# A change to a kernel

A Trainium2 kernel in Tile. Each change is traced through the code before it is run; then its result is given, and at the end why.

## The inputs

From the reference program:

~~~python
D_MODEL = 1024
BATCH = 1
SEQ = 512
DEPTH = 1
DEC_BATCH = 1
DEC_SEQ = 1024
PAST_LEN = 128
HEAD_DIM = 64
N_Q_HEADS = 8
N_KV_HEADS = 2
GROUP = N_Q_HEADS // N_KV_HEADS
ATTN_W = N_Q_HEADS * HEAD_DIM
KV_W = N_KV_HEADS * HEAD_DIM
POOL_WINDOWS = (2, 4, 8, 16)
POOL_CH = 128
POOL_W = POOL_CH * len(POOL_WINDOWS)
MIX_W = ATTN_W + POOL_W
IN_W = ATTN_W + 2 * KV_W + POOL_W
D_FF = 4 * D_MODEL
PLE_DIM = 256
GRID_W = 64
ROPE_THETA = 10000.0
ROPE_PAIRS = HEAD_DIM // 4
Q_BLOCK = 128
EPS = 1e-6
kernel_name = "hybrid_gqa_pool_encoder"
_drawn_inputs = setup_inputs
def setup_inputs(seed: int = 0) -> dict:
    key = jax.random.key(seed)
    ks = jax.random.split(key, 20)
    f32 = jnp.float32
    def nrm(k, shape, scale):
        return jax.random.normal(k, shape, f32) * scale
    def gain(k, shape):
        return 1.0 + 0.05 * jax.random.normal(k, shape, f32)
    return {
        "x_prompt": nrm(ks[0], (BATCH, SEQ, D_MODEL), 1.0),
        "x_sample": nrm(ks[1], (DEC_BATCH, DEC_SEQ, D_MODEL), 1.0),
        "p_prompt": nrm(ks[2], (DEPTH, BATCH, SEQ, PLE_DIM), 1.0),
        "p_sample": nrm(ks[3], (DEPTH, DEC_BATCH, DEC_SEQ, PLE_DIM), 1.0),
        "norm_mix_g": gain(ks[4], (DEPTH, D_MODEL)),
        "w_in": nrm(ks[5], (DEPTH, D_MODEL, IN_W), D_MODEL ** -0.5),
        "q_norm_g": gain(ks[6], (DEPTH, HEAD_DIM)),
        "k_norm_g": gain(ks[7], (DEPTH, HEAD_DIM)),
        "w_pool": nrm(ks[8], (DEPTH, len(POOL_WINDOWS), POOL_CH, POOL_CH), POOL_CH ** -0.5),
        "pool_scale": gain(ks[9], (DEPTH, POOL_W)),
        "w_out": nrm(ks[10], (DEPTH, MIX_W, D_MODEL), MIX_W ** -0.5),
        "norm_mlp_g": gain(ks[11], (DEPTH, D_MODEL)),
        "w_up": nrm(ks[12], (DEPTH, D_MODEL, D_FF), D_MODEL ** -0.5),
        "w_down": nrm(ks[13], (DEPTH, D_FF, D_MODEL), D_FF ** -0.5),
        "norm_ple_g": gain(ks[14], (DEPTH, D_MODEL)),
        "w_ple_gate": nrm(ks[15], (DEPTH, D_MODEL, D_MODEL), D_MODEL ** -0.5),
        "w_ple_proj": nrm(ks[16], (DEPTH, PLE_DIM, D_MODEL), PLE_DIM ** -0.5),
        "final_norm_g": gain(ks[17], (D_MODEL,)),
    }
def setup_inputs(seed=0):
    import zlib
    import numpy as np
    out = dict(_drawn_inputs(seed))
    spreads = {}
    factors = {'q_norm_g': 8.0, 'k_norm_g': 8.0, 'norm_ple_g': 24.969}
    for name, (base, spread) in spreads.items():
        noise = np.random.default_rng([zlib.crc32(name.encode()), seed]).standard_normal(out[name].shape)
        drawn = base * np.exp(spread * noise) if base else spread * noise
        out[name] = __import__('jax').numpy.asarray(drawn.astype(out[name].dtype))
    for name, factor in factors.items():
        out[name] = (out[name] * factor).astype(out[name].dtype)
    return out
~~~

## The kernel

This version passes the check below.

~~~python
import math
from collections import deque
from contextlib import ExitStack
import concourse.bass as bass
import concourse.tile as tile
from concourse import mybir
from concourse._compat import with_exitstack
F32 = mybir.dt.float32
F32R = mybir.dt.float32r
AF = mybir.ActivationFunctionType
ALU = mybir.AluOpType
AX = mybir.AxisListType
PSUM = bass.MemoryType.PSUM
DRAM = bass.MemoryType.DRAM
NOSYNC = mybir.DependencyInfo(mybir.DependencyClass.NoSync, mybir.DependencyReason.DATA)
P = 128
D = 1024
KD = D // P
EPS = 1e-6
NQ, NKV, HD = 8, 2, 64
NH = NQ + NKV
WINDOWS = (2, 4, 8, 16)
PAD = 8
SEQS = ((0, 8), (8, 4))
NT = 12
NF = 32
CH = 512
SLOT = 2 * (CH + 2 * PAD)
NSLOT = 49
@with_exitstack
def encoder_layer(ctx, tc, xT, xn, pT, w1, w2, w_pool, w_out, w_up, w_down, w_gate, w_proj,
                  g_mix, g_ple, g_mlp, g_fin, q_g, k_g, p_scale, cs, edge, ident, y_prompt, y_sample):
    nc = tc.nc
    ve, sc, gp, sy = nc.vector, nc.scalar, nc.gpsimd, nc.sync
    last_pe = [None]
    class pe:
        @staticmethod
        def matmul(*a, **k):
            last_pe[0] = nc.tensor.matmul(*a, **k).ins
        @staticmethod
        def transpose(*a, **k):
            last_pe[0] = nc.tensor.transpose(*a, **k).ins
    def load(dst, src, eng=None):
        ins = (eng or sy).dma_start(dst, src).ins
        if last_pe[0] is not None:
            tc.add_manual_dep(ins, last_pe[0].name, NOSYNC, reason="load not before its turn")
    def as32(ap):
        return ap.bitcast(F32)
    const = ctx.enter_context(tc.tile_pool(name="const", bufs=1))
    small = ctx.enter_context(tc.tile_pool(name="small", bufs=4))
    slots = ctx.enter_context(tc.tile_pool(name="slots", bufs=NSLOT))
    dram = ctx.enter_context(tc.tile_pool(name="dram", bufs=1, space=DRAM))
    pst = ctx.enter_context(tc.tile_pool(name="pst", bufs=2, space=PSUM))
    ctx.enter_context(tc.manual_schedule(engines={mybir.EngineType.PE}))
    def slot(shape, dt, name):
        n = math.prod(shape[1:])
        full = slots.tile([P, SLOT], dt, tag="s", name=name)
        v = full[:, 0:n]
        if len(shape) == 3:
            v = v.rearrange("p (a b) -> p a b", a=shape[1])
        elif len(shape) == 4:
            v = v.rearrange("p (a b c) -> p a b c", a=shape[1], b=shape[2])
        return v
    def tp_ps(name):
        return pst.tile([P, CH], F32, tag="tp", name=name)
    def psum_tags(**tags):
        pool = tc.alloc_tile_pool(name="ps_" + "_".join(tags), bufs=1, space=PSUM, reuse_waits="tile")
        def get(tag, name):
            return pool.tile([P, tags[tag][0] * CH], F32, tag=tag, name=name, bufs=tags[tag][1])
        return get, pool.release
    mhalf = const.tile([P, NH], F32, name="mhalf")
    gp.memset(mhalf, -0.5)
    def rstd_of(ss, eps, name, n=1):
        r = small.tile([P, NH], F32, tag="rstd", name=name, bufs=6)
        gp.tensor_scalar(r[:, :n], ss[:, :n], eps, None, op0=ALU.add)
        gp.tensor_tensor(r[:, :n], r[:, :n], mhalf[:, :n], op=ALU.pow)
        return r
    def three(a, b):
        return ((a[0], b[0]), (a[0], b[1]), (a[1], b[0]))
    qs_d = [dram.tile([P, NQ * P], F32, name=f"qs_d{t}") for t in range(NT)]
    yT_d = [[dram.tile([P, 4, CH], F32, name=f"yT_d{c}_{i}") for i in range(2)] for c in range(3)]
    ps, ps_free = psum_tags(z=(3, 2))
    xt, W1, W2 = {}, {}, {}
    def load_x(t):
        raw = slot([P, KD, P], F32, f"xt{t}")
        load(raw, xT[t])
        nat = slot([P, D], F32, f"xn{t}")
        load(nat, xn[t * P:(t + 1) * P, :])
        return raw, nat
    def split_x(t, raw, nat):
        hi = slot([P, KD, P], F32R, f"xh{t}")
        lo = slot([P, KD, P], F32R, f"xl{t}")
        sc.copy(hi, raw)
        gp.tensor_tensor(lo, raw, as32(hi), op=ALU.subtract)
        ss = small.tile([P, 1], F32, tag="ss", name=f"ssx{t}")
        sc.activation(nat, nat, AF.Square, scale=1.0 / math.sqrt(D), accum_out=ss)
        xt[t] = ((hi, lo), rstd_of(ss, EPS, f"rx{t}"))
    x0 = load_x(0)
    gmix_sb = const.tile([P, KD], F32, name="gmix_sb")
    load(gmix_sb, g_mix)
    w2raw = {}
    def load_w(k):
        raw = slot([P, D], F32, f"w1r{k}")
        load(raw, w1[k])
        if k % 2 == 0:
            w2raw[k // 2] = slot([P, 2, 256], F32, f"w2r{k}")
            load(w2raw[k // 2], w2[k // 2])
            w2t = slot([P, 2, 2, 256], F32R, f"w2_{k}")
            W2[k], W2[k + 1] = [[w2t[:, b, i] for i in range(2)] for b in range(2)]
        W1[k] = [slot([P, D], F32R, f"w1_{k}_{i}") for i in range(2)]
        g = gmix_sb[:, k:k + 1]
        for r, W in ((raw, W1[k]), (w2raw[k // 2][:, k % 2], W2[k])):
            sc.activation(W[0], r, AF.Copy, scale=g)
            ve.scalar_tensor_tensor(W[1], r, g, as32(W[0]), op0=ALU.mult, op1=ALU.subtract)
    load_w(0)
    split_x(0, *x0)
    x1 = load_x(1)
    load_w(1)
    split_x(1, *x1)
    for k in range(2, KD):
        load_w(k)
    x2 = load_x(2)
    id_sb = const.tile([P, P], F32, name="id_sb")
    load(id_sb, ident)
    gple_sb = const.tile([P, KD], F32, name="gple_sb")
    load(gple_sb, g_ple)
    psc_sb = const.tile([P, 4], F32, name="psc_sb")
    load(psc_sb, p_scale)
    edge_sb = const.tile([P, 4, 2 * PAD], F32, name="edge_sb")
    load(edge_sb, edge)
    csr = slot([P, 2, 8, 32], F32, "csr")
    load(csr, cs)
    tab = {}
    for nm, g in (("q", q_g), ("k", k_g)):
        graw = small.tile([P, HD], F32, tag="graw", name=f"g{nm}", bufs=2)
        load(graw, g)
        if nm == "k":
            gp.tensor_scalar(graw, graw, 8.0, None, op0=ALU.mult)
        tb = slot([P, 2, 8, HD], F32, f"tab{nm}")
        for i in range(2):
            gp.tensor_tensor(
                tb[:, i].rearrange("p a (b c) -> p a b c", b=2),
                graw.rearrange("p (b c) -> p b c", b=2).unsqueeze(1).to_broadcast([P, 8, 2, 32]),
                csr[:, i].unsqueeze(2).to_broadcast([P, 8, 2, 32]), op=ALU.mult)
            tab[nm, i] = tb[:, i]
    def transpose4(dst, src):
        for i in range(4):
            pe.transpose(dst[:, i * P:(i + 1) * P], src[:, i * P:(i + 1) * P], id_sb)
    zs = {}
    def mm_k(t, k):
        if k == 0:
            zs[t] = ps("z", f"z{t}")
        z = zs[t]
        for i, (x_, w_) in enumerate(((0, 0), (0, 1), (1, 0))):
            st, sp = (k == 0 and i == 0), (k == KD - 1 and i == 2)
            x = xt[t][0][x_][:, k, :]
            pe.matmul(z[:, 0:512], x, W1[k][w_][:, 0:512], start=st, stop=sp)
            pe.matmul(z[:, 512:1024], x, W1[k][w_][:, 512:1024], start=st, stop=sp)
            pe.matmul(z[:, 1024:1280], x, W2[k][w_], start=st, stop=sp)
    ks, vs, uT = {}, {}, {}
    def start_chunk(c):
        ks[c] = [slot([P, NKV, CH], F32R, f"ks{c}_{i}") for i in range(2)]
        vs[c] = slot([P, 4, NKV, P], F32R, f"vs{c}")
    def start_u(c):
        two = [slot([P, 2, CH + 2 * PAD], F32, f"uT{c}{i}") for i in range(2)]
        uT[c] = two
        for i in range(2):
            if c != 1:
                gp.memset(two[i][:, :, 0:PAD], 0.0)
            if c != 0:
                gp.memset(two[i][:, :, PAD + CH:], 0.0)
    ev = {}
    def evac(t, s):
        j = t - SEQS[s][0]
        c, b = t // 4, t % 4
        z = zs.pop(t)
        r = xt.pop(t)[1][:, 0:1]
        s1 = slot([P, D], F32, f"ea{t}")
        s2 = slot([P, D], F32, f"eb{t}")
        qz = s1[:, 0:NH * HD].rearrange("p (h d) -> p h d", h=NH)
        kd = s1[:, NH * HD:NH * HD + 256].rearrange("p (g e d) -> p g e d", g=NKV, e=2)
        un, qd = s2[:, 0:512], s2[:, 512:1024].rearrange("p (h d) -> p h d", h=NQ)
        sc.activation(un, z[:, 768:1280], AF.Copy, scale=r)
        sc.activation(s1[:, 0:NH * HD], z[:, 0:NH * HD], AF.Copy, scale=r)
        vsrc = z[:, 640:768].rearrange("p (g d) -> p g d", g=NKV)
        sc.activation(vs[c][:, b, :, 0:HD], vsrc, AF.Copy, scale=r)
        ve.scalar_tensor_tensor(vs[c][:, b, :, HD:P], vsrc, r, as32(vs[c][:, b, :, 0:HD]),
                                op0=ALU.mult, op1=ALU.subtract)
        a = slot([P, NH, HD], F32, f"ra{t}")
        ve.tensor_tensor(a, qz, qz, op=ALU.mult)
        hs = small.tile([P, NH], F32, tag="hs", name=f"hs{t}", bufs=2)
        ve.tensor_reduce(hs, a, axis=AX.X, op=ALU.add)
        hr = rstd_of(hs, HD * EPS, f"hr{t}", NH)
        ve.tensor_tensor(qz, qz, hr.unsqueeze(2).to_broadcast([P, NH, HD]), op=ALU.mult)
        for dst, i in ((a, 0), (qz, 1)):
            ve.tensor_tensor(dst[:, 0:NQ], qz[:, 0:NQ],
                             tab["q", i][:, j, :].unsqueeze(1).to_broadcast([P, NQ, HD]), op=ALU.mult)
            ve.tensor_tensor(dst[:, NQ:NH], qz[:, NQ:NH],
                             tab["k", i][:, j, :].unsqueeze(1).to_broadcast([P, NKV, HD]), op=ALU.mult)
        ve.tensor_tensor(qd[:, :, 0:32], a[:, 0:NQ, 0:32], qz[:, 0:NQ, 32:64], op=ALU.subtract)
        ve.tensor_tensor(qd[:, :, 32:64], a[:, 0:NQ, 32:64], qz[:, 0:NQ, 0:32], op=ALU.add)
        def dup(ap):
            return ap.unsqueeze(2).to_broadcast([P, NKV, 2, 32])
        ve.tensor_tensor(kd[:, :, :, 0:32], dup(a[:, NQ:NH, 0:32]), dup(qz[:, NQ:NH, 32:64]), op=ALU.subtract)
        ve.tensor_tensor(kd[:, :, :, 32:64], dup(a[:, NQ:NH, 32:64]), dup(qz[:, NQ:NH, 0:32]), op=ALU.add)
        ev[t] = (un, s2[:, 512:1024], s1[:, NH * HD:NH * HD + 256])
    def turn_u(t):
        c, b = t // 4, t % 4
        if c not in uT:
            start_u(c)
        up = tp_ps(f"up{t}")
        transpose4(up, ev[t][0])
        upv = up.rearrange("p (i g t) -> p i g t", i=2, g=2)
        if t == 3:
            start_u(1)
        for i in range(2):
            sc.copy(uT[c][i][:, :, PAD + b * P:PAD + (b + 1) * P], upv[:, i])
            if t == 3:
                sc.copy(uT[1][i][:, :, 0:PAD], upv[:, i, :, P - PAD:P])
            if t == 4:
                sc.copy(uT[0][i][:, :, PAD + CH:], upv[:, i, :, 0:PAD])
    def turn_qk(t):
        c, b = t // 4, t % 4
        _, qd, kd = ev.pop(t)
        qp = tp_ps(f"qp{t}")
        transpose4(qp, qd)
        kp = tp_ps(f"kp{t}")
        for i in range(NKV):
            pe.transpose(kp[:, i * P:(i + 1) * P], kd[:, i * P:(i + 1) * P], id_sb)
        qs = slot([P, 4, 2, P], F32R, f"qs{t}")
        qpv = qp.rearrange("p (i t) -> p i t", i=4)
        for e in range(2):
            h0, l0 = (0, HD) if e == 0 else (HD, 0)
            sc.copy(qs[h0:h0 + HD, :, e, :], qpv[h0:h0 + HD])
            ve.tensor_tensor(qs[l0:l0 + HD, :, e, :], qpv[h0:h0 + HD], as32(qs[h0:h0 + HD, :, e, :]),
                             op=ALU.subtract)
        sy.dma_start(qs_d[t], as32(qs).rearrange("p i e t -> p (i e t)"))
        kpv = kp[:, 0:NKV * P].rearrange("p (g t) -> p g t", g=NKV)
        kh, kl = ks[c]
        sc.copy(kh[:, :, b * P:(b + 1) * P], kpv)
        ve.tensor_tensor(kl[:, :, b * P:(b + 1) * P], kpv, as32(kh[:, :, b * P:(b + 1) * P]), op=ALU.subtract)
    wpt = slot([P, 2, 4 * P], F32R, "wp")
    wp = [wpt[:, i].rearrange("p (a b) -> p a b", a=4) for i in range(2)]
    wpr = slot([P, 4, P], F32, "wpr")
    load(wpr, w_pool)
    sc.copy(wp[0], wpr)
    gp.tensor_tensor(wp[1], wpr, as32(wp[0]), op=ALU.subtract)
    def pool_window(c, g):
        w, W_ = WINDOWS[g], CH + 2 * PAD
        src = uT[c][g // 2][:, g % 2]
        ab = slot([P, 2, W_], F32, f"win{c}{g}")
        cur, oth = ab[:, 0], ab[:, 1]
        lo, hi, h = 1, W_, 1
        gp.tensor_tensor(cur[:, lo:hi], src[:, lo - 1:hi - 1], src[:, lo:hi], op=ALU.add)
        while 2 * h < w:
            lo, hi = lo + h, hi - h
            gp.tensor_tensor(oth[:, lo:hi], cur[:, lo - h:hi - h], cur[:, lo + h:hi + h], op=ALU.add)
            cur, oth, h = oth, cur, 2 * h
        for at, e, here in ((PAD, 0, c != 1), (PAD + CH - h, PAD, c != 0)):
            if here:
                gp.tensor_tensor(cur[:, at:at + h], cur[:, at:at + h], edge_sb[:, g, e:e + h], op=ALU.mult)
        dd = oth[:, 0:CH]
        ve.scalar_tensor_tensor(dd, cur[:, PAD:PAD + CH], 1.0 / w, src[:, PAD:PAD + CH], op0=ALU.mult,
                                op1=ALU.subtract)
        dhl = slot([P, 2, CH], F32R, f"dhl{c}{g}")
        sc.copy(dhl[:, 0], dd)
        gp.tensor_tensor(dhl[:, 1], dd, as32(dhl[:, 0]), op=ALU.subtract)
        return c, g, dhl
    def pool_product(c, g, dhl):
        py = tp_ps(f"py{c}{g}")
        for i, (w_, d_) in enumerate(three([w[:, g, :] for w in wp], [dhl[:, 0], dhl[:, 1]])):
            pe.matmul(py, w_, d_, start=i == 0, stop=i == 2)
        y = slot([P, 2, CH], F32R, f"y{c}{g}")
        sc.activation(y[:, 0], py, AF.Copy, scale=psc_sb[:, g:g + 1])
        ve.scalar_tensor_tensor(y[:, 1], py, psc_sb[:, g:g + 1], as32(y[:, 0]), op0=ALU.mult, op1=ALU.subtract)
        for i in range(2):
            sy.dma_start(yT_d[c][i][:, g, :], as32(y[:, i]))
    start_chunk(0)
    mm_k(0, 0)
    for k in range(1, KD):
        mm_k(0, k)
        mm_k(1, k - 1)
    evac(0, 0)
    mm_k(1, KD - 1)
    evac(1, 0)
    split_x(2, *x2)
    nxt = load_x(3)
    products = []
    for t in range(2, NT):
        if t % 4 == 0:
            start_chunk(t // 4)
        for k in range(KD):
            mm_k(t, k)
            if t == 2 and k == 1:
                turn_u(0)
            if k == 1:
                turn_u(t - 1)
            if k == 3 and t + 1 < NT:
                split_x(t + 1, *nxt)
                if t + 2 < NT:
                    nxt = load_x(t + 2)
            if t == 2 and k == 4:
                turn_qk(0)
            if k == 6:
                turn_qk(t - 1)
            if t in (5, 6, 8, 9) and k in (3, 7):
                products.append(pool_window(int(t >= 8), 3 - 2 * (t in (6, 9)) - (k == 7)))
            if t in (7, 8, 10, 11) and k in (2, 4):
                pool_product(*products.pop(0))
        evac(t, 0 if t < 8 else 1)
    ps_free()
    ps, ps_free = psum_tags(s=(2, 2), acc=(1, 2))
    fill = deque()
    WO = []
    hT, cat, qsb = {}, {}, {}
    def load_wo(k):
        raw = slot([P, D], F32, f"wor{k}")
        load(raw, w_out[k * P:(k + 1) * P, :])
        WO.append([slot([P, D], F32R, f"wo{k}_{i}") for i in range(2)])
        sc.copy(WO[k][0], raw)
        gp.tensor_tensor(WO[k][1], raw, as32(WO[k][0]), op=ALU.subtract)
    def load_q(t):
        qsb[t] = slot([P, NQ, P], F32R, f"qb{t}")
        load(as32(qsb[t]).rearrange("p h t -> p (h t)"), qs_d[t])
    def load_cat(t):
        cat[t] = [slot([P, KD, P], F32R, f"cat{t}_{i}") for i in range(2)]
        b = t % 4
        for i in range(2):
            load(as32(cat[t][i][:, 4:8, :]), yT_d[t // 4][i][:, :, b * P:(b + 1) * P])
    class Unit:
        def __init__(self, s, t, g):
            self.s, self.t, self.g = s, t, g
            self.t0, self.n = SEQS[s]
            self.nc = self.n // 4
            self.id = f"{t}_{g}"
            self.sums = small.tile([P, 4, 2], F32, tag="sums", name=f"sums{self.id}", bufs=3)
            self.pr = {}
            self.o = None
            self.pt = {}
        def score(self, j):
            hq, nch = self.g * 4 + j, self.nc
            S = ps("s", f"S{self.id}{j}")
            for c in range(nch):
                for i in range(2):
                    pe.matmul(S[:, c * CH:(c + 1) * CH], qsb[self.t][:, hq, :], ks[self.t0 // 4 + c][i][:, self.g, :],
                              start=i == 0, stop=i == 1)
            nm = small.tile([P, 1], F32, tag="nm", name=f"nm{self.id}{j}")
            ve.tensor_reduce(nm, S[:, :nch * CH], axis=AX.X, op=ALU.max, negate=True)
            for c in range(nch):
                if j % 2 == 0:
                    self.pr[j // 2, c] = slot([P, 2, CH], F32, f"pr{self.id}{j}{c}")
                sc.activation(self.pr[j // 2, c][:, j % 2], S[:, c * CH:(c + 1) * CH], AF.Exp, bias=nm,
                              accum_out=self.sums[:, j, c:c + 1])
            rr = small.tile([P, 1], F32, tag="rr", name=f"rr{self.id}{j}")
            if nch == 2:
                ve.tensor_tensor(rr, self.sums[:, j, 0:1], self.sums[:, j, 1:2], op=ALU.add)
                ve.reciprocal(rr, rr)
            else:
                ve.reciprocal(rr, self.sums[:, j, 0:1])
            for c in range(nch):
                p = self.pr[j // 2, c][:, j % 2]
                gp.tensor_scalar(p, p, rr, 1.0, op0=ALU.mult, op1=ALU.mult)
        def turn(self, kt):
            tp = tp_ps(f"tp{self.id}{kt}")
            c, b = kt // 4, kt % 4
            for j in range(4):
                pe.transpose(tp[:, j * P:(j + 1) * P], self.pr[j // 2, c][:, j % 2, b * P:(b + 1) * P], id_sb)
            pt = slot([P, 2, CH], F32R, f"pt{self.id}{kt}")
            sc.copy(pt[:, 0], tp)
            ve.tensor_tensor(pt[:, 1], tp, as32(pt[:, 0]), op=ALU.subtract)
            self.pt[kt] = pt
        def weigh(self, kt):
            if kt == 0:
                self.o = ps("acc", f"o{self.id}")
            v = vs[self.t0 // 4 + kt // 4][:, kt % 4, self.g, :]
            pt = self.pt.pop(kt)
            for i in range(2):
                pe.matmul(self.o, v, pt[:, i], start=kt == 0 and i == 0, stop=kt == self.n - 1 and i == 1)
            if kt == self.n - 1:
                self.finish()
        def finish(self):
            g, o = self.g, self.o
            ob = slot([P, D], F32, f"ob{self.id}")
            oc = ob[:, 512:768].rearrange("p (i t) -> p i t", i=2)
            sc.copy(ob[0:HD, 0:512], o[HD:P])
            ov = o.rearrange("p (i e t) -> p i e t", i=2, e=2)
            obv = ob[:, 0:512].rearrange("p (i e t) -> p i e t", i=2, e=2)
            for e in range(2):
                ve.tensor_tensor(oc[e * HD:(e + 1) * HD], ov[0:HD, :, e, :], obv[0:HD, :, e, :], op=ALU.add)
            ch, cl = (x[:, 2 * g:2 * g + 2, :] for x in cat[self.t])
            sc.copy(ch, oc)
            gp.tensor_tensor(cl, oc, as32(ch), op=ALU.subtract)
            if g == NKV - 1:
                fill.extend(out_proj(self.t))
    def out_proj(t):
        st = {}
        def piece(half, q):
            def go():
                sl = slice(half * CH, (half + 1) * CH)
                if half == 0 and q == 0:
                    hT[t] = slot([P, D], F32, f"h{t}")
                    load(hT[t], xn[t * P:(t + 1) * P, :])
                if q == 0:
                    st[half] = ps("acc", f"po{t}{half}")
                for k in ((4, 5), (6, 7), (0, 1), (2, 3))[q]:
                    for i, (x_, w_) in enumerate(three([c[:, k, :] for c in cat[t]], [w[:, sl] for w in WO[k]])):
                        pe.matmul(st[half], x_, w_, start=k == 4 and i == 0, stop=k == 3 and i == 2)
                if q == 3:
                    ve.tensor_tensor(hT[t][:, sl], st[half], hT[t][:, sl], op=ALU.add)
            return go
        return [piece(half, q) for half in range(2) for q in range(4)]
    units = [(s, t, g) for s in range(2) for t in range(SEQS[s][0], sum(SEQS[s])) for g in range(NKV)]
    for k in range(KD):
        load_wo(k)
    load_q(0)
    load_cat(0)
    early = deque([lambda: None, lambda: turn_u(NT - 1), lambda: None, lambda: turn_qk(NT - 1)])
    prev, lag = None, deque()
    for idx, u in enumerate(units + [None]):
        cur = Unit(*u) if u is not None else None
        if u is not None and u[2] == 0 and u[1] + 1 < NT:
            load_q(u[1] + 1)
        if u is not None and u[2] == 1 and u[1] + 1 < NT:
            load_cat(u[1] + 1)
        for j in range(4):
            if cur:
                cur.score(j)
            if early:
                early.popleft()()
            if idx == 1:
                fill.append(lambda p=pool_window(2, 3 - j): pool_product(*p))
            fresh = []
            if prev:
                per = prev.n // 4
                for kt in range(j * per, (j + 1) * per):
                    prev.turn(kt)
                    fresh.append((prev, kt))
            for _ in range(1 if cur else 2):
                if fill:
                    fill.popleft()()
            while lag:
                un_, kt = lag.popleft()
                un_.weigh(kt)
            lag.extend(fresh)
        prev = cur
    while lag:
        un_, kt = lag.popleft()
        un_.weigh(kt)
    while fill:
        fill.popleft()()
    ps_free()
    ps, ps_free = psum_tags(d=(2, 3))
    mT = {}
    def mt(c, i, k):
        return mT[c, i, k // 2][:, k % 2, :]
    gm = slot([P, D], F32, "gm")
    load(gm, g_mlp)
    def prep(t):
        c, b = t // 4, t % 4
        if b == 0:
            for i in range(2):
                for a in range(4):
                    mT[c, i, a] = slot([P, 2, CH], F32R, f"m{c}_{i}_{a}")
        m = slot([P, D], F32, f"mn{t}")
        ss = small.tile([P, 1], F32, tag="ss", name=f"ssm{t}")
        sc.activation(m, hT[t], AF.Square, scale=1.0 / math.sqrt(D), accum_out=ss)
        r = rstd_of(ss, EPS, f"rm{t}")
        ve.scalar_tensor_tensor(m, hT[t], r[:, 0:1], gm, op0=ALU.mult, op1=ALU.mult)
        for q in range(2):
            tp = tp_ps(f"mt{t}{q}")
            transpose4(tp, m[:, q * CH:(q + 1) * CH])
            tpv = tp.rearrange("p (a k t) -> p a k t", a=2, k=2)
            for a in range(2):
                hi, lo = (mT[c, i, 2 * q + a][:, :, b * P:(b + 1) * P] for i in range(2))
                sc.copy(hi, tpv[:, a])
                ve.tensor_tensor(lo, tpv[:, a], as32(hi), op=ALU.subtract)
    WM = {}
    def load_mlp(f):
        W = []
        for nm, src in (("u", w_up[f]), ("d", w_down[f * P:(f + 1) * P, :])):
            raw = slot([P, D], F32, f"w{nm}r{f}")
            load(raw, src)
            hl = [slot([P, D], F32R, f"w{nm}{i}_{f}") for i in range(2)]
            sc.copy(hl[0], raw)
            gp.tensor_tensor(hl[1], raw, as32(hl[0]), op=ALU.subtract)
            W.append(hl)
        WM[f] = W
    rr_ = {}
    def up(f, c):
        pu = tp_ps(f"pu{f}{c}")
        for k in range(KD):
            sl = slice(k * P, (k + 1) * P)
            for i, (w_, m_) in enumerate(three([w[:, sl] for w in WM[f][0]], [mt(c, 0, k), mt(c, 1, k)])):
                pe.matmul(pu, w_, m_, start=k == 0 and i == 0, stop=k == KD - 1 and i == 2)
        a = small.tile([P, CH], F32, tag="ra", name=f"ra{f}{c}", bufs=1)
        r = slot([P, 2, CH], F32R, f"r{f}{c}")
        sc.activation(a, pu, AF.Relu)
        sc.activation(r[:, 0], a, AF.Square)
        ve.tensor_tensor(a, a, a, op=ALU.mult)
        ve.tensor_tensor(r[:, 1], a, as32(r[:, 0]), op=ALU.subtract)
        rr_[f, c] = r
    def down(f, c):
        r = rr_.pop((f, c))
        for b in range(4):
            t = c * 4 + b
            pd = ps("d", f"pd{f}{t}")
            bs = slice(b * P, (b + 1) * P)
            for i, (x_, w_) in enumerate(three([r[:, 0, bs], r[:, 1, bs]], WM[f][1])):
                for half in range(2):
                    sl = slice(half * CH, (half + 1) * CH)
                    pe.matmul(pd[:, sl], x_, w_[:, sl], start=i == 0, stop=i == 2)
            ve.tensor_tensor(hT[t], pd, hT[t], op=ALU.add)
    load_mlp(0)
    for t in range(4):
        prep(t)
    load_mlp(1)
    order = [(f, c) for c in range(3) for f in range(2)] + [(f, c) for f in range(2, NF) for c in range(3)]
    for i, fc in enumerate(order):
        up(*fc)
        if i in (0, 1):
            prep(4 + 2 * i)
            prep(5 + 2 * i)
        if i in (2, 3):
            prep(4 + 2 * i)
            prep(5 + 2 * i)
        if i:
            down(*order[i - 1])
        f, c = fc
        if i == 5:
            load_mlp(2)
        elif f >= 2 and c == 0 and f + 1 < NF:
            load_mlp(f + 1)
    down(*order[-1])
    ps_free()
    ps, ps_free = psum_tags(g=(1, 6))
    WG, WP = [], []
    for k in range(KD):
        raw = slot([P, D], F32, f"wgr{k}")
        load(raw, w_gate[k * P:(k + 1) * P, :])
        WG.append([slot([P, D], F32R, f"wg{k}_{i}") for i in range(2)])
        g = gple_sb[:, k:k + 1]
        sc.activation(WG[k][0], raw, AF.Copy, scale=g)
        ve.scalar_tensor_tensor(WG[k][1], raw, g, as32(WG[k][0]), op0=ALU.mult, op1=ALU.subtract)
    for k in range(2):
        raw = slot([P, D], F32, f"wpr{k}")
        load(raw, w_proj[k * P:(k + 1) * P, :])
        WP.append([slot([P, D], F32R, f"wpj{k}_{i}") for i in range(2)])
        sc.copy(WP[k][0], raw)
        gp.tensor_tensor(WP[k][1], raw, as32(WP[k][0]), op=ALU.subtract)
    gf = slot([P, D], F32, "gf")
    load(gf, g_fin)
    gt = {}
    def gate_in(t):
        pp = slot([P, 4, 2, P], F32R, f"pp{t}")
        raw = small.tile([P, 2, P], F32, tag="praw", name=f"pr{t}", bufs=1)
        load(raw, pT[t])
        sc.copy(pp[:, 0], raw)
        gp.tensor_tensor(pp[:, 1], raw, as32(pp[:, 0]), op=ALU.subtract)
        junk = slot([P, D], F32, f"jk{t}")
        ss = small.tile([P, 1], F32, tag="ss", name=f"ssg{t}")
        sc.activation(junk, hT[t], AF.Square, scale=1.0 / math.sqrt(D), accum_out=ss)
        r = rstd_of(ss, EPS, f"rg{t}")
        hl = [slot([P, D], F32R, f"hg{t}_{i}") for i in range(2)]
        for q in range(2):
            tp = tp_ps(f"ht{t}{q}")
            sl = slice(q * CH, (q + 1) * CH)
            transpose4(tp, hT[t][:, sl])
            sc.copy(hl[0][:, sl], tp)
            ve.tensor_tensor(hl[1][:, sl], tp, as32(hl[0][:, sl]), op=ALU.subtract)
        gt[t] = (pp, r, hl, junk)
    def gate(t):
        pp, r, hl, sig = gt.pop(t)
        ss = small.tile([P, 2], F32, tag="ssf", name=f"ssf{t}")
        sq = slot([P, D], F32, f"sq{t}")
        for half in range(2):
            sl = slice(half * CH, (half + 1) * CH)
            pj = ps("g", f"pj{t}{half}")
            for k in range(2):
                for i, (x_, w_) in enumerate(three([pp[:, a, k, :] for a in range(2)], [w[:, sl] for w in WP[k]])):
                    pe.matmul(pj, x_, w_, start=k == 0 and i == 0, stop=k == 1 and i == 2)
            pg = ps("g", f"pg{t}{half}")
            for k in range(KD):
                ksl = slice(k * P, (k + 1) * P)
                for i, (x_, w_) in enumerate(three([x[:, ksl] for x in hl], [w[:, sl] for w in WG[k]])):
                    pe.matmul(pg, x_, w_, start=k == 0 and i == 0, stop=k == KD - 1 and i == 2)
            if half == 0 and t + 1 < NT:
                gate_in(t + 1)
            sc.activation(sig[:, sl], pg, AF.Sigmoid, scale=r[:, 0:1])
            ve.tensor_tensor(sig[:, sl], pj, sig[:, sl], op=ALU.mult)
            ve.tensor_tensor(hT[t][:, sl], hT[t][:, sl], sig[:, sl], op=ALU.add)
            sc.activation(sq[:, sl], hT[t][:, sl], AF.Square, scale=1.0 / math.sqrt(D), accum_out=ss[:, half:half + 1])
        gp.tensor_tensor(ss[:, 0:1], ss[:, 0:1], ss[:, 1:2], op=ALU.add)
        r3 = rstd_of(ss, EPS, f"rf{t}")
        dst, b = (y_sample, t) if t < 8 else (y_prompt, t - 8)
        for half in range(2):
            sl = slice(half * CH, (half + 1) * CH)
            ve.scalar_tensor_tensor(hT[t][:, sl], hT[t][:, sl], r3[:, 0:1], gf[:, sl], op0=ALU.mult, op1=ALU.mult)
            sy.dma_start(dst[0, b * P:(b + 1) * P, sl], hT[t][:, sl])
    gate_in(0)
    for t in range(NT):
        gate(t)
    ps_free()
_OUTS = [((1, 512, 1024), "float32"), ((1, 1024, 1024), "float32")]
def _layout(inputs):
    import numpy as np
    f = {k: np.asarray(v) for k, v in inputs.items()}
    x = np.concatenate([f["x_sample"][0], f["x_prompt"][0]], 0)
    p = np.concatenate([f["p_sample"][0, 0], f["p_prompt"][0, 0]], 0)
    def tiles_T(a):
        return a.reshape(NT, P, a.shape[1] // P, P).transpose(0, 3, 2, 1)
    perm = np.concatenate([np.arange(0, 16), np.arange(32, 48), np.arange(16, 32), np.arange(48, 64)])
    w = f["w_in"][0]
    cols = np.concatenate([h_ * HD + perm for h_ in range(NH)] + [np.arange(NH * HD, 1280)])
    w = w[:, cols].reshape(KD, P, 1280)
    def rows(g):
        return np.broadcast_to(g, (P, g.shape[-1]))
    pos = np.arange(1024)
    inv = np.float32(10000.0) ** (-np.arange(16, dtype=np.float32) / np.float32(16))
    ang = np.concatenate([(pos // 64).astype(np.float32)[:, None] * inv,
                          (pos % 64).astype(np.float32)[:, None] * inv], 1)
    cs = np.stack([np.cos(ang), np.sin(ang)]).astype(np.float32)
    cs = cs.reshape(2, 8, P, 32).transpose(2, 0, 1, 3)
    edge = np.ones((4, 2 * PAD), np.float32)
    for g, win in enumerate(WINDOWS):
        half = win // 2
        for i in range(half):
            edge[g, i] = np.float32(win) / np.float32(i + half)
            edge[g, PAD + i] = np.float32(win) / np.float32(win - i)
    edge = np.broadcast_to(edge, (P, 4, 2 * PAD))
    return {
        "xT": tiles_T(x), "xn": x, "pT": tiles_T(p),
        "w1": w[:, :, :1024], "w2": w[:, :, 1024:].reshape(4, 2, P, 256).transpose(0, 2, 1, 3),
        "w_pool": f["w_pool"][0].transpose(1, 0, 2),
        "w_out": f["w_out"][0],
        "w_up": f["w_up"][0].reshape(KD, P, NF, P).transpose(2, 1, 0, 3).reshape(NF, P, D),
        "w_down": f["w_down"][0], "w_gate": f["w_ple_gate"][0], "w_proj": f["w_ple_proj"][0],
        "g_mix": f["norm_mix_g"][0].reshape(KD, P).T, "g_ple": f["norm_ple_g"][0].reshape(KD, P).T,
        "g_mlp": rows(f["norm_mlp_g"][0]), "g_fin": rows(f["final_norm_g"]),
        "q_g": rows(f["q_norm_g"][0][perm]), "k_g": rows(f["k_norm_g"][0][perm]),
        "p_scale": f["pool_scale"][0].reshape(4, P).T,
        "cs": cs, "edge": edge, "ident": np.eye(P, dtype=np.float32),
    }
def kernel(**inputs):
    import numpy as _np
    import concourse.bacc as _bacc
    import concourse.tile as _tile
    from concourse import mybir as _mybir
    from concourse.bass_utils import run_bass_kernel_spmd as _run
    nc = _bacc.Bacc("TRN2", target_bir_lowering=False, num_devices=1)
    arrays, args = {}, []
    for name, a in _layout(inputs).items():
        a = _np.ascontiguousarray(a)
        arrays[f"in_{name}_dram"] = a
        args.append(nc.dram_tensor(f"in_{name}_dram", a.shape, _mybir.dt.from_np(a.dtype), kind="ExternalInput").ap())
    for i, (shape, dtype) in enumerate(_OUTS):
        dt = _mybir.dt.from_np(_np.dtype(dtype))
        args.append(nc.dram_tensor(f"out_{i}_dram", shape, dt, kind="ExternalOutput").ap())
    with _tile.TileContext(nc) as tc:
        encoder_layer(tc, *args)
    r = _run(nc, [arrays], core_ids=[0])
    return tuple(r.results[0][f"out_{i}_dram"] for i in range(len(_OUTS)))
~~~

## The check

Each version is built for the chip and then run in the instruction-level simulator with its race detector on. The run must end, and the outputs must be finite and agree with the reference within bounds. A version can fail by a data race, a semaphore race, a deadlock, NaN or inf, wrong values, a read of memory that it has not written, or a refusal by the build. The simulator fills memory that was never written with NaN and refuses most reads of bytes that still belong to an earlier tile. Tile gives a tile its slot at its first write; tiles of one tag take their slots in the order in which the code first writes them, while other ready work may be reordered; a deadlock over slots is found when the kernel is built. The race detector takes semaphore waits and drains, with what follows from them, as order. Queue order serves between TensorE's matmuls and transposes, except in the row-tile case below; on another engine it does not order a compute instruction's write after an earlier compute instruction's read, whatever the distance. It also counts as data races, when nothing orders them, two engines on one PSUM bank and 32-partition quadrant, reads included; two matmuls from different row tiles of one tiling mode into one bank and quadrant; and two Pool instructions in which different Q7 cores both read or both write the same 16 partitions, the cores being counted from each operand's start partition. A wait on an engine's compute instruction covers its earlier compute instructions. Most reads of SBUF or PSUM bytes last written under another tensor's name are refused, padding included.

## Change 1, to the kernel above

~~~diff
--- before.py
+++ after.py
@@ -31,8 +31,8 @@
 def encoder_layer(ctx, tc, xT, xn, pT, w1, w2, w_pool, w_out, w_up, w_down, w_gate, w_proj,
                   g_mix, g_ple, g_mlp, g_fin, q_g, k_g, p_scale, cs, edge, ident, y_prompt, y_sample):
     nc = tc.nc
+    last_pe = [None]
     ve, sc, gp, sy = nc.vector, nc.scalar, nc.gpsimd, nc.sync
-    last_pe = [None]
     class pe:
         @staticmethod
         def matmul(*a, **k):
@@ -40,10 +40,10 @@
         @staticmethod
         def transpose(*a, **k):
             last_pe[0] = nc.tensor.transpose(*a, **k).ins
-    def load(dst, src, eng=None):
-        ins = (eng or sy).dma_start(dst, src).ins
+    def load(dst, src):
+        ins = sy.dma_start(dst, src).ins
         if last_pe[0] is not None:
-            tc.add_manual_dep(ins, last_pe[0].name, NOSYNC, reason="load not before its turn")
+            tc.add_manual_dep(ins, last_pe[0].name, NOSYNC, reason="not before its turn")
     def as32(ap):
         return ap.bitcast(F32)
     const = ctx.enter_context(tc.tile_pool(name="const", bufs=1))
@@ -51,7 +51,8 @@
     slots = ctx.enter_context(tc.tile_pool(name="slots", bufs=NSLOT))
     dram = ctx.enter_context(tc.tile_pool(name="dram", bufs=1, space=DRAM))
     pst = ctx.enter_context(tc.tile_pool(name="pst", bufs=2, space=PSUM))
-    ctx.enter_context(tc.manual_schedule(engines={mybir.EngineType.PE}))
+    eng = mybir.EngineType
+    ctx.enter_context(tc.manual_schedule(engines={eng.PE, eng.Activation, eng.DVE, eng.Pool}))
     def slot(shape, dt, name):
         n = math.prod(shape[1:])
         full = slots.tile([P, SLOT], dt, tag="s", name=name)
@@ -91,14 +92,12 @@
         hi = slot([P, KD, P], F32R, f"xh{t}")
         lo = slot([P, KD, P], F32R, f"xl{t}")
         sc.copy(hi, raw)
-        gp.tensor_tensor(lo, raw, as32(hi), op=ALU.subtract)
+        ve.tensor_tensor(lo, raw, as32(hi), op=ALU.subtract)
         ss = small.tile([P, 1], F32, tag="ss", name=f"ssx{t}")
         sc.activation(nat, nat, AF.Square, scale=1.0 / math.sqrt(D), accum_out=ss)
         xt[t] = ((hi, lo), rstd_of(ss, EPS, f"rx{t}"))
-    x0 = load_x(0)
+    w2raw = {}
     gmix_sb = const.tile([P, KD], F32, name="gmix_sb")
-    load(gmix_sb, g_mix)
-    w2raw = {}
     def load_w(k):
         raw = slot([P, D], F32, f"w1r{k}")
         load(raw, w1[k])
@@ -108,17 +107,24 @@
             w2t = slot([P, 2, 2, 256], F32R, f"w2_{k}")
             W2[k], W2[k + 1] = [[w2t[:, b, i] for i in range(2)] for b in range(2)]
         W1[k] = [slot([P, D], F32R, f"w1_{k}_{i}") for i in range(2)]
+        return raw, w2raw[k // 2][:, k % 2]
+    def split_w(k, raws):
         g = gmix_sb[:, k:k + 1]
-        for r, W in ((raw, W1[k]), (w2raw[k // 2][:, k % 2], W2[k])):
+        for r, W in zip(raws, (W1[k], W2[k])):
             sc.activation(W[0], r, AF.Copy, scale=g)
             ve.scalar_tensor_tensor(W[1], r, g, as32(W[0]), op0=ALU.mult, op1=ALU.subtract)
-    load_w(0)
+    load(gmix_sb, g_mix)
+    x0 = load_x(0)
+    raws = [load_w(0)]
+    x1 = load_x(1)
+    raws += [load_w(1)]
     split_x(0, *x0)
-    x1 = load_x(1)
-    load_w(1)
+    split_w(0, raws[0])
     split_x(1, *x1)
-    for k in range(2, KD):
-        load_w(k)
+    for k in range(1, KD):
+        if k + 1 < KD:
+            raws.append(load_w(k + 1))
+        split_w(k, raws[k])
     x2 = load_x(2)
     id_sb = const.tile([P, P], F32, name="id_sb")
     load(id_sb, ident)
@@ -191,6 +197,9 @@
         hs = small.tile([P, NH], F32, tag="hs", name=f"hs{t}", bufs=2)
         ve.tensor_reduce(hs, a, axis=AX.X, op=ALU.add)
         hr = rstd_of(hs, HD * EPS, f"hr{t}", NH)
+        ev[t] = (un, s2[:, 512:1024], s1[:, NH * HD:NH * HD + 256], (j, qz, a, qd, kd, hr))
+    def rotary(t):
+        j, qz, a, qd, kd, hr = ev[t][3]
         ve.tensor_tensor(qz, qz, hr.unsqueeze(2).to_broadcast([P, NH, HD]), op=ALU.mult)
         for dst, i in ((a, 0), (qz, 1)):
             ve.tensor_tensor(dst[:, 0:NQ], qz[:, 0:NQ],
@@ -203,7 +212,6 @@
             return ap.unsqueeze(2).to_broadcast([P, NKV, 2, 32])
         ve.tensor_tensor(kd[:, :, :, 0:32], dup(a[:, NQ:NH, 0:32]), dup(qz[:, NQ:NH, 32:64]), op=ALU.subtract)
         ve.tensor_tensor(kd[:, :, :, 32:64], dup(a[:, NQ:NH, 32:64]), dup(qz[:, NQ:NH, 0:32]), op=ALU.add)
-        ev[t] = (un, s2[:, 512:1024], s1[:, NH * HD:NH * HD + 256])
     def turn_u(t):
         c, b = t // 4, t % 4
         if c not in uT:
@@ -221,7 +229,7 @@
                 sc.copy(uT[0][i][:, :, PAD + CH:], upv[:, i, :, 0:PAD])
     def turn_qk(t):
         c, b = t // 4, t % 4
-        _, qd, kd = ev.pop(t)
+        _, qd, kd, _ = ev.pop(t)
         qp = tp_ps(f"qp{t}")
         transpose4(qp, qd)
         kp = tp_ps(f"kp{t}")
@@ -259,11 +267,11 @@
         for at, e, here in ((PAD, 0, c != 1), (PAD + CH - h, PAD, c != 0)):
             if here:
                 gp.tensor_tensor(cur[:, at:at + h], cur[:, at:at + h], edge_sb[:, g, e:e + h], op=ALU.mult)
-        dd = oth[:, 0:CH]
-        ve.scalar_tensor_tensor(dd, cur[:, PAD:PAD + CH], 1.0 / w, src[:, PAD:PAD + CH], op0=ALU.mult,
-                                op1=ALU.subtract)
+        dd = cur[:, PAD:PAD + CH]
+        gp.tensor_scalar(dd, dd, 1.0 / w, 1.0, op0=ALU.mult, op1=ALU.mult)
+        gp.tensor_tensor(dd, dd, src[:, PAD:PAD + CH], op=ALU.subtract)
         dhl = slot([P, 2, CH], F32R, f"dhl{c}{g}")
-        sc.copy(dhl[:, 0], dd)
+        gp.tensor_scalar(dhl[:, 0], dd, 1.0, 1.0, op0=ALU.mult, op1=ALU.mult)
         gp.tensor_tensor(dhl[:, 1], dd, as32(dhl[:, 0]), op=ALU.subtract)
         return c, g, dhl
     def pool_product(c, g, dhl):
@@ -275,6 +283,15 @@
         ve.scalar_tensor_tensor(y[:, 1], py, psc_sb[:, g:g + 1], as32(y[:, 0]), op0=ALU.mult, op1=ALU.subtract)
         for i in range(2):
             sy.dma_start(yT_d[c][i][:, g, :], as32(y[:, i]))
+    cat, qsb = {}, {}
+    def load_q(t):
+        qsb[t] = slot([P, NQ, P], F32R, f"qb{t}")
+        load(as32(qsb[t]).rearrange("p h t -> p (h t)"), qs_d[t])
+    def load_cat(t):
+        cat[t] = [slot([P, KD, P], F32R, f"cat{t}_{i}") for i in range(2)]
+        b = t % 4
+        for i in range(2):
+            load(as32(cat[t][i][:, 4:8, :]), yT_d[t // 4][i][:, :, b * P:(b + 1) * P])
     start_chunk(0)
     mm_k(0, 0)
     for k in range(1, KD):
@@ -286,47 +303,47 @@
     split_x(2, *x2)
     nxt = load_x(3)
     products = []
+    rotary(0)
     for t in range(2, NT):
         if t % 4 == 0:
             start_chunk(t // 4)
         for k in range(KD):
             mm_k(t, k)
-            if t == 2 and k == 1:
-                turn_u(0)
+            if t == 2:
+                if k == 0:
+                    turn_u(0)
+                if k == 3:
+                    turn_qk(0)
             if k == 1:
                 turn_u(t - 1)
-            if k == 3 and t + 1 < NT:
+            if k == 2 and t + 1 < NT:
                 split_x(t + 1, *nxt)
                 if t + 2 < NT:
                     nxt = load_x(t + 2)
-            if t == 2 and k == 4:
-                turn_qk(0)
+            if k == 3:
+                rotary(t - 1)
+                if 5 <= t < NT:
+                    products += [pool_window(int(t >= 9), g) for g in {5: (3,), 6: (2,), 7: (1,), 8: (0,), 9: (3,), 10: (2,),
+                                                                 11: (1, 0)}[t]]
             if k == 6:
                 turn_qk(t - 1)
-            if t in (5, 6, 8, 9) and k in (3, 7):
-                products.append(pool_window(int(t >= 8), 3 - 2 * (t in (6, 9)) - (k == 7)))
-            if t in (7, 8, 10, 11) and k in (2, 4):
+            if 6 <= t and k == 4:
                 pool_product(*products.pop(0))
+            if t == NT - 1 and k == 5:
+                load_q(0)
         evac(t, 0 if t < 8 else 1)
     ps_free()
     ps, ps_free = psum_tags(s=(2, 2), acc=(1, 2))
     fill = deque()
     WO = []
-    hT, cat, qsb = {}, {}, {}
+    hT = {}
     def load_wo(k):
-        raw = slot([P, D], F32, f"wor{k}")
-        load(raw, w_out[k * P:(k + 1) * P, :])
-        WO.append([slot([P, D], F32R, f"wo{k}_{i}") for i in range(2)])
+        WO.append(slot([P, D], F32, f"wor{k}"))
+        load(WO[k], w_out[k * P:(k + 1) * P, :])
+    def split_wo(k):
+        raw, WO[k] = WO[k], [slot([P, D], F32R, f"wo{k}_{i}") for i in range(2)]
         sc.copy(WO[k][0], raw)
         gp.tensor_tensor(WO[k][1], raw, as32(WO[k][0]), op=ALU.subtract)
-    def load_q(t):
-        qsb[t] = slot([P, NQ, P], F32R, f"qb{t}")
-        load(as32(qsb[t]).rearrange("p h t -> p (h t)"), qs_d[t])
-    def load_cat(t):
-        cat[t] = [slot([P, KD, P], F32R, f"cat{t}_{i}") for i in range(2)]
-        b = t % 4
-        for i in range(2):
-            load(as32(cat[t][i][:, 4:8, :]), yT_d[t // 4][i][:, :, b * P:(b + 1) * P])
     class Unit:
         def __init__(self, s, t, g):
             self.s, self.t, self.g = s, t, g
@@ -334,7 +351,7 @@
             self.nc = self.n // 4
             self.id = f"{t}_{g}"
             self.sums = small.tile([P, 4, 2], F32, tag="sums", name=f"sums{self.id}", bufs=3)
-            self.pr = {}
+            self.pr, self.S = {}, {}
             self.o = None
             self.pt = {}
         def score(self, j):
@@ -346,18 +363,22 @@
                               start=i == 0, stop=i == 1)
             nm = small.tile([P, 1], F32, tag="nm", name=f"nm{self.id}{j}")
             ve.tensor_reduce(nm, S[:, :nch * CH], axis=AX.X, op=ALU.max, negate=True)
-            for c in range(nch):
+            self.S[j] = S, nm
+        def soften(self, j):
+            S, nm = self.S.pop(j)
+            for c in range(self.nc):
                 if j % 2 == 0:
                     self.pr[j // 2, c] = slot([P, 2, CH], F32, f"pr{self.id}{j}{c}")
                 sc.activation(self.pr[j // 2, c][:, j % 2], S[:, c * CH:(c + 1) * CH], AF.Exp, bias=nm,
                               accum_out=self.sums[:, j, c:c + 1])
+        def norm(self, j):
             rr = small.tile([P, 1], F32, tag="rr", name=f"rr{self.id}{j}")
-            if nch == 2:
+            if self.nc == 2:
                 ve.tensor_tensor(rr, self.sums[:, j, 0:1], self.sums[:, j, 1:2], op=ALU.add)
                 ve.reciprocal(rr, rr)
             else:
                 ve.reciprocal(rr, self.sums[:, j, 0:1])
-            for c in range(nch):
+            for c in range(self.nc):
                 p = self.pr[j // 2, c][:, j % 2]
                 gp.tensor_scalar(p, p, rr, 1.0, op0=ALU.mult, op1=ALU.mult)
         def turn(self, kt):
@@ -365,10 +386,11 @@
             c, b = kt // 4, kt % 4
             for j in range(4):
                 pe.transpose(tp[:, j * P:(j + 1) * P], self.pr[j // 2, c][:, j % 2, b * P:(b + 1) * P], id_sb)
-            pt = slot([P, 2, CH], F32R, f"pt{self.id}{kt}")
-            sc.copy(pt[:, 0], tp)
-            ve.tensor_tensor(pt[:, 1], tp, as32(pt[:, 0]), op=ALU.subtract)
-            self.pt[kt] = pt
+            self.pt[kt] = tp
+        def split(self, kt):
+            tp, self.pt[kt] = self.pt[kt], slot([P, 2, CH], F32R, f"pt{self.id}{kt}")
+            sc.copy(self.pt[kt][:, 0], tp)
+            ve.tensor_tensor(self.pt[kt][:, 1], tp, as32(self.pt[kt][:, 0]), op=ALU.subtract)
         def weigh(self, kt):
             if kt == 0:
                 self.o = ps("acc", f"o{self.id}")
@@ -376,8 +398,7 @@
             pt = self.pt.pop(kt)
             for i in range(2):
                 pe.matmul(self.o, v, pt[:, i], start=kt == 0 and i == 0, stop=kt == self.n - 1 and i == 1)
-            if kt == self.n - 1:
-                self.finish()
+            return kt == self.n - 1
         def finish(self):
             g, o = self.g, self.o
             ob = slot([P, D], F32, f"ob{self.id}")
@@ -410,42 +431,69 @@
             return go
         return [piece(half, q) for half in range(2) for q in range(4)]
     units = [(s, t, g) for s in range(2) for t in range(SEQS[s][0], sum(SEQS[s])) for g in range(NKV)]
-    for k in range(KD):
-        load_wo(k)
-    load_q(0)
     load_cat(0)
-    early = deque([lambda: None, lambda: turn_u(NT - 1), lambda: None, lambda: turn_qk(NT - 1)])
-    prev, lag = None, deque()
-    for idx, u in enumerate(units + [None]):
-        cur = Unit(*u) if u is not None else None
-        if u is not None and u[2] == 0 and u[1] + 1 < NT:
-            load_q(u[1] + 1)
-        if u is not None and u[2] == 1 and u[1] + 1 < NT:
-            load_cat(u[1] + 1)
-        for j in range(4):
-            if cur:
-                cur.score(j)
-            if early:
-                early.popleft()()
-            if idx == 1:
-                fill.append(lambda p=pool_window(2, 3 - j): pool_product(*p))
-            fresh = []
-            if prev:
-                per = prev.n // 4
-                for kt in range(j * per, (j + 1) * per):
-                    prev.turn(kt)
-                    fresh.append((prev, kt))
-            for _ in range(1 if cur else 2):
-                if fill:
-                    fill.popleft()()
-            while lag:
-                un_, kt = lag.popleft()
-                un_.weigh(kt)
-            lag.extend(fresh)
-        prev = cur
-    while lag:
-        un_, kt = lag.popleft()
-        un_.weigh(kt)
+    kv_d = [dram.tile([P, D], F32, name=f"kv_d{i}") for i in range(3)]
+    def flat(ap):
+        return as32(ap).rearrange("p a b -> p (a b)" if len(ap.shape) == 3 else "p a b c -> p (a b c)")
+    def store_kv():
+        for d_, x in zip(kv_d, (*ks.pop(2), vs.pop(2))):
+            sy.dma_start(d_, flat(x))
+    def load_k():
+        ks[2] = [slot([P, NKV, CH], F32R, f"ksr{i}") for i in range(2)]
+        for d_, x in zip(kv_d, ks[2]):
+            load(flat(x), d_)
+    def load_v():
+        vs[2] = slot([P, 4, NKV, P], F32R, "vsr")
+        load(flat(vs[2]), kv_d[2])
+    def product():
+        pool_product(*products.pop(0))
+    first_prompt = 4 * NKV * SEQS[0][1]
+    extras = {1: (lambda: turn_u(NT - 1),), 2: (product,), 3: (lambda: rotary(NT - 1),), 5: (product,),
+              8: (lambda: turn_qk(NT - 1), store_kv), first_prompt - 2: (load_k,), first_prompt: (load_v,)}
+    turning, lag, last, done = [], [], None, []
+    for at in range(4 * len(units) + 6):
+        idx, j = divmod(at, 4)
+        if j == 0:
+            cur = Unit(*units[idx]) if idx < len(units) else None
+            if cur and cur.g == 0 and cur.t + 1 < NT:
+                load_q(cur.t + 1)
+        if cur and cur.g == 0 and j == 2 and cur.t:
+            load_cat(cur.t)
+        if 1 <= at < 9:
+            load_wo(at - 1)
+        for un_ in done:
+            un_.finish()
+        fresh = turning.pop(0) if turning else []
+        if last:
+            last[0].soften(last[1])
+            last[0].norm(last[1])
+            if last[1] == 3:
+                n = last[0].n
+                turning += [[(last[0], kt) for kt in range(i * n // 4, (i + 1) * n // 4)] for i in range(4)]
+        if cur:
+            cur.score(j)
+        filled = bool(fill)
+        if filled:
+            done = [un_ for un_, kt in lag if un_.weigh(kt)]
+        for un_, kt in fresh:
+            un_.turn(kt)
+        for un_, kt in fresh:
+            un_.split(kt)
+        if not filled:
+            done = [un_ for un_, kt in lag if un_.weigh(kt)]
+        for _ in range(1 if cur else 2):
+            if fill:
+                fill.popleft()()
+        lag = fresh
+        last = (cur, j) if cur else None
+        for go in extras.get(at, ()):
+            go()
+        if 3 <= at < 11:
+            split_wo(at - 3)
+        if at in (16, 19, 22, 25):
+            fill.append(lambda p=pool_window(2, (at - 16) // 3): pool_product(*p))
+    for un_ in done:
+        un_.finish()
     while fill:
         fill.popleft()()
     ps_free()
@@ -480,11 +528,15 @@
         for nm, src in (("u", w_up[f]), ("d", w_down[f * P:(f + 1) * P, :])):
             raw = slot([P, D], F32, f"w{nm}r{f}")
             load(raw, src)
+            W.append(raw)
+        WM[f] = W
+    def split_mlp(f):
+        for i, nm in enumerate("ud"):
+            raw = WM[f][i]
             hl = [slot([P, D], F32R, f"w{nm}{i}_{f}") for i in range(2)]
             sc.copy(hl[0], raw)
             gp.tensor_tensor(hl[1], raw, as32(hl[0]), op=ALU.subtract)
-            W.append(hl)
-        WM[f] = W
+            WM[f][i] = hl
     rr_ = {}
     def up(f, c):
         pu = tp_ps(f"pu{f}{c}")
@@ -513,7 +565,9 @@
     load_mlp(0)
     for t in range(4):
         prep(t)
+    split_mlp(0)
     load_mlp(1)
+    split_mlp(1)
     order = [(f, c) for c in range(3) for f in range(2)] + [(f, c) for f in range(2, NF) for c in range(3)]
     for i, fc in enumerate(order):
         up(*fc)
@@ -526,10 +580,14 @@
         if i:
             down(*order[i - 1])
         f, c = fc
-        if i == 5:
+        if i == 4:
             load_mlp(2)
+        elif i == 5:
+            split_mlp(2)
         elif f >= 2 and c == 0 and f + 1 < NF:
             load_mlp(f + 1)
+        elif f >= 2 and c == 1 and f + 1 < NF:
+            split_mlp(f + 1)
     down(*order[-1])
     ps_free()
     ps, ps_free = psum_tags(g=(1, 6))
~~~

### Trace

1. Hunks in order.
- `load` loses `eng`. `manual_schedule` covers PE, Activation, DVE and Pool.
- `split_x` takes its low half on DVE. `load_w` splits into `load_w`/`split_w`.
- `evac` splits into `evac`/`rotary`, and `ev[t]` gets a fourth field.
- `pool_window` works in place on Pool.
- `load_q`/`load_cat` move up. Turns, rotary, windows and products move in the t loop.
- `load_wo` and `score` split in parts. The attention loop is rewritten over `at`. Chunk 2's keys and values go through DRAM `kv_d`.
- `load_mlp`/`split_mlp` separate.

2. Can fixed order on four engines deadlock? Code order is a legal schedule if, at each first write, the tiles of a tag that the writing instruction or later code still needs, plus the new one, fit its bufs. Steps 5, 7, 8 and 11 count this.

3. Startup. `load_w(k)` returns raw and `w2raw[k // 2][:, k % 2]`; odd k uses the pair loaded one call earlier. `gmix_sb` is loaded before `split_w(0)`. The loop k=1..7 appends `raws[k+1]` before `split_w(k)`, so k=7 reads `raws[7]`. All eight weights are split before `mm_k(0, 0)`. Nothing is read early.

4. Projection loop data. `rotary(0)` follows `evac(0)`. At t=2, k=0 does `turn_u(0)`; k=3 does `turn_qk(0)`, then `rotary(1)`; k=6 does `turn_qk(1)`. `_, qd, kd, _` matches four fields. The window at t=5, k=3 needs the right pad of `uT[0]`, filled by `turn_u(4)` at t=5, k=1. Chunk 1 windows start at t=9, after `turn_u(7)` at t=8. Windows append 1 each for t=5..10 and 2 at t=11, 8 in all; products pop at t=6..11 (6) and in `extras` at 2 and 5 (2).

5. Slots there, worst at t=9, k=3: W1/W2 20, tables 2, `wp` 1, ks/vs at most 9, uT 4, x(9), x(10) and raw x(11) 6, ev(8) at most 3, pending dhl 1, new win and dhl 2. That is at most 48 of 49. At t=8 the uT pair is chunks 0 and 1, again at most 48. At t=11 no further x tile exists, which pays for two windows. z: `evac(t)` precedes z(t+2), two buffers.

6. Window on Pool. `dd = cur[:, PAD:PAD + CH]`. For w=16 the valid range ends as 8 to W_-7, covering 8..519. For w=2, `cur` holds 1..527. The edge multiply comes before the scale. All operands are SBUF from partition 0, so each Q7 core stays on its own 16 partitions, and Tile orders the dependent instructions. `dhl[:, 0]` is an F32R output of Pool; Pool already writes F32R low halves. A missing rounding would matter to precision.

7. Attention schedule. Unit k scores at 4k..4k+3, softens one step later, turns at 4k+5..4k+8, weighs at 4k+6..4k+9 and finishes at 4k+10. At step 4k+8 `turning.pop(0)` comes before the append. Exactly one branch of `filled` sets `done`, so each unit finishes once. The last unit, 23, turns at 97..100 and weighs at 98..101; the range is 102 and `finish` follows the loop. PSUM `s`: `soften(j-1)` precedes `score(j)`. `tp`: two turns then two splits, two buffers. `acc`: `finish` at 4k+10 runs before the next unit's first weigh, and `piece` closes one half before the next opens, so one `o` and one `po`. `sums` has three buffers and needs one.

8. Slots in attention. Out-projection 0 runs at 14..21. Four chunk 2 products put the queue behind: op1 at 24..31, op2 at 34..41, op5 at 58..65. At step 63: WO 16; ks/vs of chunks 0 and 1 6, reloaded ks 2; hT 6; pr of unit 15 4, of unit 14 at most 4; lagging pt 2; qsb 2; cat 5, 6, 7 6. The sum is at most 48, and `filled` is true, so weigh drops the old pt before `split` takes new ones. At 64 the four old ks tiles are dead before `load_v`. At step 8: WO 13, ks/vs 9, uT 2, `wp` 1, ev(11) 2, pr at most 8, pt 4, q 2, cat 2, that is at most 43. At step 25 the sum is about 44. It fits.

9. Is chunk 2 written before the store? `turn_u(11)` at 1, `rotary(11)` at 3 and `turn_qk(11)`, then `store_kv`, at 8. All of ks[2] is written then, and `evac` wrote both halves of vs[2]. Each is 1024 words, as `kv_d`'s [P, D]. Only units of t>=8 read index 2: scores from 64, after `load_k` at 62; weights from 70, after `load_v` at 64. A DMA reading what another wrote needs the first one's completion; these are Tile tensors, as `qs_d` is, so Tile places the wait.

10. Other reads. `load_wo` runs at 1..8 and `split_wo` at 3..10, before piece 0 at 14. `load_cat(1)` at 10 reads yT_d[0], whose last product was at t=9; `load_cat(4)` at 34 reads chunk 1, finished at 5; `load_cat(8)` at 66 reads chunk 2, popped by 33. `pool_window` in the lambda's default is evaluated at once, with g = 0, 1, 2, 3 at 16, 19, 22, 25. `load_q(0)` at t=11 reads an old store.

11. MLP. hT 12, mT 24. At i=3: W 8, gm 1, mn 1, r 2 gives 48. At i=5 before `down`: W0 and W1 at most 8, raws 2, r 2 gives at most 48; after it W0 is dead, and `split_mlp(2)` takes at most 36+4+2+4+1 = 47. For f>=2, `load_mlp` at c=0 and `split_mlp` at c=1 take at most 47; `up(f+1, 0)` comes after. The last f loads nothing.

12. Weighing. No fault was found. The riskiest access is the reload of chunk 2 under tight slots; `load_k` at `first_prompt - 2` and the count of at most 48 close it. Left open are the builder's handling of four manual engines and the Pool's F32R rounding. The forecast is a pass.

Verdict before the run: it passes the check (chance of passing: 85 in 100).

### Result

The version passed the check.

## Why change 1 passed

A near version deadlocked:

~~~text
DeadlockException: Deadlock detected!
Tile ob6_1_4592 (needed by I-4593, InstTensorCopy from kernel.py::406) is waiting for a slot of tag 's' of pool 'slots' (bufs=49); all of that tag's slots are held by cat5_0_3447, cat5_1_3448, cat6_0_3803, cat6_1_3804, cat7_0_4159, cat7_1_4160, cat8_0_4515, cat8_1_4516, h0_2410, h1_2885, h2_3350, h3_3706, h4_4062, h5_4418, ks0_0_228, ks0_1_229, ks1_0_714, ks1_1_715, ks2_0_1297, ks2_1_1298, pr7_001_4382, pr7_021_4474, pr7_100_4560, pr7_101_4562, pt7_00_4543, pt7_01_4546, pt7_02_4586, pt7_03_4589, qb7_3981, qb8_4337, vs0_230, vs1_716, vs2_1299, wo0_0_1958, wo0_1_1959, wo1_0_1989, wo1_1_1990, wo2 [cut]
[cut]
~~~

From that version to this one:

~~~diff
--- before.py
+++ after.py
@@ -433,46 +433,62 @@
     units = [(s, t, g) for s in range(2) for t in range(SEQS[s][0], sum(SEQS[s])) for g in range(NKV)]
     load_cat(0)
-    extras = {1: lambda: turn_u(NT - 1), 3: lambda: rotary(NT - 1), 8: lambda: turn_qk(NT - 1)}
-    prev, lag, last, done = None, [], None, []
-    nticks = 4 * len(units) + 5
-    for at in range(nticks):
+    kv_d = [dram.tile([P, D], F32, name=f"kv_d{i}") for i in range(3)]
+    def flat(ap):
+        return as32(ap).rearrange("p a b -> p (a b)" if len(ap.shape) == 3 else "p a b c -> p (a b c)")
+    def store_kv():
+        for d_, x in zip(kv_d, (*ks.pop(2), vs.pop(2))):
+            sy.dma_start(d_, flat(x))
+    def load_k():
+        ks[2] = [slot([P, NKV, CH], F32R, f"ksr{i}") for i in range(2)]
+        for d_, x in zip(kv_d, ks[2]):
+            load(flat(x), d_)
+    def load_v():
+        vs[2] = slot([P, 4, NKV, P], F32R, "vsr")
+        load(flat(vs[2]), kv_d[2])
+    def product():
+        pool_product(*products.pop(0))
+    first_prompt = 4 * NKV * SEQS[0][1]
+    extras = {1: (lambda: turn_u(NT - 1),), 2: (product,), 3: (lambda: rotary(NT - 1),), 5: (product,),
+              8: (lambda: turn_qk(NT - 1), store_kv), first_prompt - 2: (load_k,), first_prompt: (load_v,)}
+    turning, lag, last, done = [], [], None, []
+    for at in range(4 * len(units) + 6):
         idx, j = divmod(at, 4)
         if j == 0:
-            prev, cur = (cur if at else None), (Unit(*units[idx]) if idx < len(units) else None)
+            cur = Unit(*units[idx]) if idx < len(units) else None
             if cur and cur.g == 0 and cur.t + 1 < NT:
                 load_q(cur.t + 1)
-            if cur and cur.g == 1 and cur.t + 1 < NT:
-                load_cat(cur.t + 1)
-        if at < 8:
-            load_wo(at)
+        if cur and cur.g == 0 and j == 2 and cur.t:
+            load_cat(cur.t)
+        if 1 <= at < 9:
+            load_wo(at - 1)
+        for un_ in done:
+            un_.finish()
+        fresh = turning.pop(0) if turning else []
         if last:
             last[0].soften(last[1])
-        fresh = []
+            last[0].norm(last[1])
+            if last[1] == 3:
+                n = last[0].n
+                turning += [[(last[0], kt) for kt in range(i * n // 4, (i + 1) * n // 4)] for i in range(4)]
         if cur:
             cur.score(j)
-        if prev:
-            per = prev.n // 4
-            fresh = [(prev, kt) for kt in range(j * per, (j + 1) * per)]
-            for un_, kt in fresh:
-                un_.turn(kt)
-        if last:
-            last[0].norm(last[1])
+        filled = bool(fill)
+        if filled:
+            done = [un_ for un_, kt in lag if un_.weigh(kt)]
+        for un_, kt in fresh:
+            un_.turn(kt)
         for un_, kt in fresh:
             un_.split(kt)
-        for un_ in done:
-            un_.finish()
-        done = []
+        if not filled:
+            done = [un_ for un_, kt in lag if un_.weigh(kt)]
         for _ in range(1 if cur else 2):
             if fill:
                 fill.popleft()()
-        for un_, kt in lag:
-            if un_.weigh(kt):
-                done.append(un_)
         lag = fresh
         last = (cur, j) if cur else None
-        if at in extras:
-            extras[at]()
-        if 2 <= at < 10:
-            split_wo(at - 2)
+        for go in extras.get(at, ()):
+            go()
+        if 3 <= at < 11:
+            split_wo(at - 3)
         if at in (16, 19, 22, 25):
             fill.append(lambda p=pool_window(2, (at - 16) // 3): pool_product(*p))
~~~

The tightest resource is tag `s`, with 49 slots. The near version's message lists cat5 to cat8 (8), h0 to h5 (6), ks0 to ks2 (6), four pr, four pt, qb7 and qb8 (2) and vs0 to vs2 (3). That makes 33, and the sixteen wo tiles (their list is cut) make 49. `ob6_1` needed a fiftieth. `load_cat(cur.t + 1)` had already taken cat8, and chunk 2's ks and vs had stayed resident.

In this version unit (6,1) finishes at step 62, before that step's turn and split. `load_cat(cur.t)` at `j == 2` brings cat8 only at 66. `store_kv` has freed chunk 2's three tiles, and `load_k` comes at the end of 62.

The count at that `finish` is WO 16, ks/vs 6, hT 6, cat 6, q 2, pr 6, pt 2 and ob 1, that is 45. With `if filled`, `weigh` then releases old pt tiles before `split` asks for new ones. The rule, that a tile takes its slot at first write and same-tag tiles in code order, comes from the stated Tile behaviour; the message confirms the limit. Which of the three savings alone would suffice: not run.

The trace in hindsight. The forecast was right. Step 8 decided it, by counting the slots around the move from chunk 1 to chunk 2 and naming both the DRAM reload and weigh before split. Its 48 at step 63 is an upper bound, since it allows 4 pr tiles to unit 14; only 2 remain, giving 46. Step 2 leaned on an unprinted builder property, and step 6 left the Pool's F32R rounding open. The pass settles both doubts for the build and the check, not for the chip.

To carry over. When a software pipeline is restaged over one shared slot tag, count the live tiles at each new tile's first write where phases meet, and check that the consumer which frees old tiles stands before that write in code order.
